# A change to a kernel

A Trainium2 kernel in Tile. Each change is traced through the code before it is run; then its result is given, and at the end why.

## The inputs

From the reference program:

~~~python
D_MODEL = 1024
BATCH = 1
SEQ = 256
DEPTH = 1
GRID_W = 64
CTX_LEN = 256
N_MOD = 6
EPS = 1e-6
MLA_HEADS = 4
MLA_Q_RANK = 256
MLA_KV_RANK = 128
MLA_NOPE = 128
MLA_ROPE = 64
MLA_V = 128
MLA_QK = MLA_NOPE + MLA_ROPE
ROPE_AXIS = MLA_ROPE // 2
ROPE_BASE = 10000.0
Q_BLOCK = 128
ML_HEADS = 4
ML_QK = 64
ML_V = 128
ML_CHUNK = 64
CONV_W = 3
FGATE_BIAS_LO = 3.0
FGATE_BIAS_HI = 6.0
MLA_COLS = MLA_Q_RANK + MLA_KV_RANK + MLA_ROPE
ML_COLS = 2 * ML_HEADS * ML_QK + 2 * ML_HEADS * ML_V + 4 * ML_HEADS
IN_COLS = MLA_COLS + ML_COLS
MIX_WIDTH = MLA_HEADS * MLA_V + ML_HEADS * ML_V
PEER_HEADS = 8
N_KEYS = 128
N_EXPERTS = N_KEYS * N_KEYS
PEER_DK = 256
PEER_DKH = PEER_DK // 2
PEER_TOPK = 16
PEER_BLOCK = 128
DEPTH_2 = 2
HEAD_DIM = 64
N_ATTN_HEADS = 8
ATTN_WIDTH = N_ATTN_HEADS * HEAD_DIM
DILATED_PATTERNS = ((128, 1), (512, 4), (2048, 16))
ROPE_THETA = 10000.0
NEG_INF = -1e30
N_DELTA_HEADS = 4
DELTA_DK = 128
DELTA_DV = 128
DELTA_K_WIDTH = N_DELTA_HEADS * DELTA_DK
def setup_inputs(seed=0):
    out = dict(first_inputs(seed))
    for name, value in second_inputs(seed + 1).items():
        if name != "x":
            out[name + "_2"] = value
    return out
def setup_inputs(seed=0):
    import zlib
    import numpy as np
    out = dict(_drawn_inputs(seed))
    spreads = {}
    factors = {'g_norm1': 8.0,
     'g_cq': 8.0,
     'g_ckv': 8.0,
     'g_qn': 8.0,
     'g_kn': 8.0,
     'b_igate': 64.0,
     'g_mlstm': 51.064,
     'g_norm2': 22.992,
     'ffn_conv_b_2': 26.751,
     'dn_norm_w_2': 8.0,
     'norm_pre_mix_2': 4.618,
     'norm_post_mix_2': 7.254,
     'norm_pre_ffn_2': 5.313,
     'norm_post_ffn_2': 7.549}
    for name, (base, spread) in spreads.items():
        noise = np.random.default_rng([zlib.crc32(name.encode()), seed]).standard_normal(out[name].shape)
        drawn = base * np.exp(spread * noise) if base else spread * noise
        out[name] = __import__('jax').numpy.asarray(drawn.astype(out[name].dtype))
    for name, factor in factors.items():
        out[name] = (out[name] * factor).astype(out[name].dtype)
    return out
~~~

## The kernel

This version passes the check below. Parts that the changes do not touch are left out, as marked.

~~~python
# ... lines 1 to 4 stand in the diff
from concourse import mybir
F32 = mybir.dt.float32
F32R = mybir.dt.float32r
BF = mybir.dt.bfloat16
U32 = mybir.dt.uint32
AF = mybir.ActivationFunctionType
OP = mybir.AluOpType
AX = mybir.AxisListType
PSUM = bass.MemoryType.PSUM
P = 128
D = 1024
T = 256
KD = D // P
# ... lines 18 to 20 left out
ML_H = 4
CH = 32
NB = T // CH
# ... lines 24 to 29 stand in the diff
NFF = FF // P
def consts():
    u = np.arange(P)[:, None]
    s = np.arange(P)[None, :]
    one = np.ones((P, P), np.float32)
    low = (u > s).astype(np.float32)
    upi = (u <= s).astype(np.float32)
    upp = (u < s).astype(np.float32)
    lowi = (u >= s).astype(np.float32)
    c = {}
    c["ident"] = np.eye(P, dtype=np.float32)
    seq = np.concatenate([one, one, one, low, upi, one, upp, one, one, lowi], 1)
    cb = s // CH
    pre_f = (u < CH * cb).astype(np.float32)
    loc_f = ((u >= CH * cb) & (u <= s)).astype(np.float32)
    pre_b = (u >= CH * cb + CH).astype(np.float32)
    loc_b = ((u < CH * cb + CH) & (u >= s)).astype(np.float32)
# ... lines 47 to 59 left out
    c["pm"] = np.concatenate([pm.reshape(P, -1), qm.reshape(P, -1)], 1)
    sel = np.zeros((ML_H, NB, ML_H, 2, P), np.float32)
    for h in range(ML_H):
# ... lines 63 to 65 left out
    c["sel"] = sel.reshape(ML_H * NB, ML_H * 2 * P)
    am = np.zeros((P, 2, 2, 512), np.float32)
    for blk in range(2):
        t = (np.arange(P) + blk * P)[:, None]
# ... lines 70 to 76 stand in the diff
    rows, cols = tt // 64, tt % 64
    cos = np.zeros((P, T)); sin = np.zeros((P, T))
    perm = np.zeros((P, P), np.float32)
    for p in range(P):
        r = p % ROPE
        a = (rows if r < 2 * half else cols).astype(np.float64)
        i = r % (2 * half)
        ang = (a.astype(np.float32) * np.float32(inv[i % half])).astype(np.float64)
        cos[p] = np.cos(ang)
        sin[p] = np.sin(ang) * (-1.0 if i < half else 1.0)
        q = p + half if i < half else p - half
        perm[q, p] = 1.0
    c["rope1"] = np.concatenate([cos, sin], 1).astype(np.float32)
# ... lines 90 to 94 left out
    for p in range(P):
        i = p % HD
        ang = (tt.astype(np.float32) * np.float32(inv[i % hd2])).astype(np.float64)
# ... lines 98 to 120 left out
def host(inp):
# ... lines 122 to 131 left out
    sl = [_fm(w, np.concatenate([r(256, 448), r(384, 448)])), _fm(w, r(0, 256)),
# ... lines 133 to 143 left out
    wp = g["w_pq"][0].reshape(KD, P, 8, 256).transpose(2, 1, 0, 3)
# ... lines 145 to 169 left out
    for l in range(2):
        w = g["w_in_2"][l]
        sl = [_fm(w, c) for c in cols2]
# ... lines 173 to 198 left out
        self.hi, self.lo = hi, lo
# ... lines 200 to 203 left out
class Kern:
    def __init__(self, nc, tc, I, out, dbg=None):
        self.nc, self.tc, self.I, self.out = nc, tc, I, out
        self.dbg = dbg or {}
        self.mods = {}
        self.spool = None
    def bank(self, shape=(P, 512)):
        return self.ps.tile([P, 512], F32, tag="b", name="b")
    def mm3(self, out, L, R, start, stop):
        mm = self.nc.tensor.matmul
        mm(out, L.hi, R.hi, start=start, stop=False, skip_group_check=True)
        mm(out, L.hi, R.lo, start=False, stop=False, skip_group_check=True)
        mm(out, L.lo, R.hi, start=False, stop=stop, skip_group_check=True)
    def mm(self, out, l, r, start=True, stop=True):
        self.nc.tensor.matmul(out, l, r, start=start, stop=stop, skip_group_check=True)
    def split(self, src, shape, hi="act", lo="dve"):
# ... lines 220 to 222 left out
    def split_into(self, dst, src, hi="act", lo="dve"):
        nc = self.nc
        if hi == "act":
            nc.scalar.activation(dst.hi, src, AF.Copy)
        else:
            nc.vector.tensor_copy(dst.hi, src)
        e = nc.vector if lo == "dve" else nc.gpsimd
        e.tensor_tensor(dst.lo, src, dst.hi.bitcast(F32), op=OP.subtract)
# ... lines 231 to 233 left out
    def raw(self, src, n=2048):
        raw = self.wpool.tile([P, 2048], F32, tag="raw", name="raw", bufs=3)
        self.nc.sync.dma_start(raw[:, :n], src)
        return raw[:, :n]
    def wtile(self, n):
        pool, bufs = self.spool or (self.wpool, 2)
        h = pool.tile([P, 1024], F32R, tag="wh", name="wh", bufs=bufs)
        l = pool.tile([P, 1024], F32R, tag="wl", name="wl", bufs=bufs)
        return Split(h, l)[:, :n]
    def wsplit(self, src, n=1024, **kw):
        s = self.wtile(n)
        if len(src.shape) == 3:
            s = s.r("p (k c) -> p k c", k=src.shape[1])
        self.split_into(s, src, **kw)
        return s
    def upmm(self, w, hT, out):
# ... lines 250 to 255 stand in the diff
        n, m = rows.shape
        r = self.S([n, m], name="rc")
        self.nc.scalar.activation(r, rows, AF.Copy)
        for b in range(m // P):
            self.mm(out[:, b * n:(b + 1) * n], r[:, b * P:(b + 1) * P], self.ident[:n, :n])
    def rsqrt_steps(self, src, n, scale):
        a, t, r, q = [self.S([P, n], name="rq") for _ in range(4)]
# ... lines 263 to 284 left out
    def rsqrt_cols(self, src, n, scale):
        g = self.rsqrt_steps(src, n, scale)
        while True:
            try:
                next(g)
            except StopIteration as e:
                return e.value
    def bcast_row(self, out, col, start=True):
        self.mm(out, col.to_broadcast([P, P]), self.ident, start=start)
    def dump(self, name, ap):
        if name in self.dbg:
            if isinstance(ap, list):
                for i in range(4):
                    self.nc.sync.dma_start(self.dbg[name][:, i // 2, i % 2 * 512:(i % 2 + 1) * 512], ap[i])
            else:
                self.nc.sync.dma_start(self.dbg[name], ap)
    def S(self, shape, dt=F32, name="t"):
        n = (2 if dt == BF else 4) * int(np.prod(shape[1:]))
        c = min(c for c in self.classes if n <= c)
        return self.pool.tile(list(shape), dt, tag=f"c{c}", name=name, bufs=self.classes[c])
# ... lines 305 to 309 left out
    def build(self):
        nc, tc, I = self.nc, self.tc, self.I
        with ExitStack() as es:
            cp = self.cp = es.enter_context(tc.tile_pool(name="cp", bufs=1))
            self.vec = cp.tile(list(I["vec"].shape), F32, name="vec")
            self.ident = cp.tile([P, P], F32, name="ident")
# ... lines 316 to 319 left out
            self.half = cp.tile([P, 2], F32, name="half")
            nc.vector.memset(self.half, 0.0)
# ... lines 322 to 324 left out
            nc.vector.memset(self.half[0:64, 0:1], 1.0)
            nc.vector.memset(self.half[64:128, 1:2], 1.0)
            self.rp = es.enter_context(tc.tile_pool(name="rp", bufs=1, side="right", reuse_waits="tile"))
            self.xpool = ExitStack()
            self.x = self.xpool.enter_context(tc.tile_pool(name="xx", bufs=1, side="right")).tile([P, 2, D], F32, name="x")
            self.X = [self.x[:, b, h * 512:(h + 1) * 512] for b in range(2) for h in range(2)]
# ... lines 331 to 338 stand in the diff
    def block1(self):
        nc, tc, I = self.nc, self.tc, self.I
# ... lines 341 to 343 left out
        epool = early.enter_context(tc.tile_pool(name="ep", bufs=1))
        self.pool, self.classes = epool, {128: 8}
        cx = epool.tile([P, 2, D], F32, name="cx")
        nc.sync.dma_start(cx, I["ctx"])
        nc.sync.dma_start(self.ident, I["ident"])
        nc.sync.dma_start(self.vec, I["vec"])
        cc = self.S([P, KD, 2], name="cc")
        nc.sync.dma_start(cc, I["cc"])
        s2 = self.S([P, KD, 2], name="s2")
        nc.scalar.activation(s2, cc, AF.Silu)
        self.s2 = self.cp.tile([P, KD, 32], F32, name="s2p")
# ... lines 355 to 361 left out
        rs = self.rsqrt_cols(ss, 4, 1.0 / D)
        xn = []
# ... lines 364 to 370 stand in the diff
                                       op0=OP.add, op1=OP.mult)
        hT = []
        for c in range(KD):
            pt = self.bank()
            for i in range(4):
                nc.tensor.transpose(pt[:, i * P:(i + 1) * P], xn[i][:, c * P:(c + 1) * P], self.ident)
            h = Split(self.R(dt=F32R), hpool.tile([P, 512], F32R, name=f"hTl{c}"))
            h32 = epool.tile([P, 512], F32, tag="h32", name="h32", bufs=2)
# ... lines 379 to 408 stand in the diff
        proj(sb, 1, LAT, pcq[:, T:])
        ml = {}
        def lane_in():
            wgr = self.S([P, KD, 16], name="wgr")
# ... lines 413 to 415 left out
            wg = self.split(wgr, [P, KD, 16])
            pg = self.bank()
            for k in range(KD):
                self.mm3(pg[:16], wg[:, k], hT[k], k == 0, k == KD - 1)
            gt = self.S([16, 512], name="gt")
            nc.scalar.activation(gt, pg[:16], AF.Copy)
            yield
            pt = self.bank()
            for i in range(4):
                self.mm(pt[:, i * 16:(i + 1) * 16], gt[:, i * P:(i + 1) * P], self.ident[:16, :16])
            gate = self.S([P, 4, 16], name="gate")
            nc.vector.tensor_tensor(gate, pt[:, :64].rearrange("p (a b) -> p a b", a=4),
                                    bg[:, None, :].to_broadcast([P, 4, 16]), op=OP.add)
            yield
            for si, (nm, sl) in enumerate((("k", slice(0, 512)), ("q", LAT))):
                sb = slab(2 + si)
                n = sl.stop - sl.start
                ml[nm] = []
                for f in range(2):
                    pq = self.bank()
                    proj(sb, f, sl, pq[:, :n])
# ... lines 437 to 440 left out
                    nc.scalar.activation(uv, pv, AF.Copy, scale=tap(1))
# ... lines 442 to 445 left out
                    nc.scalar.activation(u, u, AF.Silu)
                    if nm == "q":
# ... lines 448 to 469 stand in the diff
                po = self.bank()
                for f in range(2):
                    proj(sb, f, LAT, po[:, f * T:(f + 1) * T])
                    yield
                nc.scalar.activation(og[:, 2 * hf:2 * hf + 2], po.rearrange("p (f t) -> p f t", f=2), AF.Sigmoid)
            for h in range(ML_H):
                nc.vector.tensor_scalar(og[:, h], og[:, h], self.v("gml", h), None, op0=OP.mult)
            yield
        def lane():
            yield from lane_in()
# ... lines 480 to 492 stand in the diff
                kk = 2 * k2 + k
# ... lines 494 to 501 stand in the diff
            for i in range(4):
                self.bcast_row(pb[:, i * P:(i + 1) * P], mod[:, m0 + hf * 4 + i, 0:1])
            self.nc.scalar.activation(gb[hf], pb, AF.Copy)
# ... lines 505 to 510 stand in the diff
        for i, y in enumerate(ys):
            if post:
                self.mark = nc.scalar.activation(self.S([P, 512], name="jj"), y, AF.Square,
                                                 accum_out=ss[:, i:i + 1])
            t = self.S([P, 512], name="jt")
            nc.vector.tensor_tensor(t, y, row[i % 2], op=OP.mult)
            ts.append(t)
        self.dg = [None, None]
        def total(s, b):
            t = self.S([P, 1], name="jtt")
            nc.vector.tensor_tensor(t, s[:, 2 * b:2 * b + 1], s[:, 2 * b + 1:2 * b + 2], op=OP.add)
            return t
        def chain(b):
            if post:
                t = total(ss, b)
                yield
                rs = yield from self.rsqrt_steps(t, 1, 1.0 / D)
            for hf in range(2):
                xs = self.X[2 * b + hf]
                if post:
                    nc.vector.scalar_tensor_tensor(xs, ts[2 * b + hf], rs, xs, op0=OP.mult, op1=OP.add)
                else:
                    nc.vector.tensor_tensor(xs, ts[2 * b + hf], xs, op=OP.add)
                if out is not None:
                    nc.sync.dma_start(out[b * P:(b + 1) * P, hf * 512:(hf + 1) * 512], xs)
                else:
                    ins = nc.scalar.activation(self.S([P, 512], name="jj"), xs, AF.Square,
                                               accum_out=s2[:, 2 * b + hf:2 * b + hf + 1])
                    if not post:
                        self.mark = ins
                yield
            if out is None:
                t = total(s2, b)
                yield
                rs = yield from self.rsqrt_steps(t, 1, 1.0 / D)
                self.dg[b] = self.S([P, P], name="jdg")
                nc.scalar.activation(self.dg[b], self.ident, AF.Copy, scale=rs)
        self.lanes(chain(0), chain(1))
    def features(self, pair, scale, bias=None):
        nc = self.nc
        out = []
        for c in range(KD):
            pt = self.bank()
            o = slice(0, T)
            for b in range(2):
                self.mm(pt[:, b * P:(b + 1) * P], self.X[2 * b + c // 4][:, c % 4 * P:(c % 4 + 1) * P], self.dg[b])
            h = pair()
            out.append(h)
            if bias is None:
                nc.scalar.activation(h.hi, pt[:, o], AF.Copy, scale=scale[:, c:c + 1])
                nc.vector.scalar_tensor_tensor(h.lo, pt[:, o], scale[:, c:c + 1], h.hi.bitcast(F32),
                                               op0=OP.mult, op1=OP.subtract)
            else:
                h32 = self.S([P, T], name="h32")
                nc.scalar.activation(h.hi, pt[:, o], AF.Identity, bias=bias[:, c:c + 1], scale=scale[:, c:c + 1])
# ... lines 566 to 572 stand in the diff
        a2 = pool.tile([P, KD], F32, name="a2")
        nc.vector.scalar_tensor_tensor(a2, self.mods[2][:, 0:8, 0], 1.0, self.v("g2", 0, 8), op0=OP.add, op1=OP.mult)
        sbq = self.raw(I["w_pq"][0]).rearrange("p (k c) -> p k c", k=KD)
        pre = self.wsplit(sbq[:, :, 0:P])
# ... lines 577 to 583 stand in the diff
        for i in range(4):
            nc.sync.dma_start(xs[:, i * 512:(i + 1) * 512], self.X[i])
        nt.close()
        self.xpool.close()
        acc = [self.bank() for _ in range(4)]
        IJW = [pool.tile([P, T], F32, name=n) for n in ("It", "Jt", "Wt", "nJt", "nWt")]
# ... lines 590 to 595 left out
        def up(j, slab, lo):
            w = self.wsplit(slab[:, (j % 2) * D:(j % 2 + 1) * D], lo=lo).r("p (k c) -> p k c", k=KD)
            return self.upmm(w, hT, self.bank()[:, :T])
        def first():
            for j in range(NJ1):
                if j % 2 == 0:
                    sb = self.raw(I["eu"][j // 2])
                pa = up(j, sb, "dve" if j % 4 == 3 else "pool")
# ... lines 604 to 609 left out
        def second():
            for hp in range(16):
                if hp == 0:
                    sb, w = sbq, pre
                else:
                    if hp % 2 == 0:
                        sb = self.raw(I["w_pq"][hp // 2]).rearrange("p (k c) -> p k c", k=KD)
# ... lines 617 to 639 left out
        K1 = lambda shape, dt: pool.tile(shape, dt, tag="k2", name="k1", bufs=6)
# ... lines 641 to 645 left out
        for t0 in range(0, T, 4):
            n, m = t0 // 32, t0 // 4 % 8
            j = NJ1 + n
            if m == 0:
                if j % 2 == 0:
                    sb = self.raw(I["eu"][j // 2])
# ... lines 652 to 659 left out
            oi = pool.tile(B, F32, tag="k2", name="ohi", bufs=6)
            oj = pool.tile(B, F32, tag="k2", name="ohj", bufs=6)
# ... lines 662 to 667 left out
            nc.scalar.activation(oj[:, 3], oj[:, 3], AF.Relu, scale=IJW[4][:, t0 + 3:t0 + 4],
                                 bias=IJW[2][:, t0 + 3:t0 + 4])
# ... lines 670 to 679 left out
        for j in range(NJ1, NKEY):
            if j in early:
                pa = early[j]
            else:
                if j % 2 == 0:
                    sb = self.raw(I["eu"][j // 2])
# ... lines 686 to 692 left out
        for j in range(NKEY):
            if j % 2 == 0:
                sb = self.raw(I["ev"][:, j * D:(j + 2) * D])
# ... lines 696 to 699 left out
            for i in range(4):
                b, hf = divmod(i, 2)
# ... lines 702 to 716 left out
    def choose(self, tp, SV, SI, IJW):
# ... lines 718 to 720 left out
        for b in range(2):
# ... lines 722 to 761 left out
            pt = self.bank()
# ... lines 763 to 769 left out
    def glanes(self, *gens):
        gens = list(gens)
        while gens:
            for g in list(gens):
                try:
                    next(g)
                except StopIteration:
                    gens.remove(g)
            yield
    def lanes(self, *gens):
        for _ in self.glanes(*gens):
            pass
    def pipe(self, units, depth=1):
        live = []
# ... lines 784 to 793 left out
    def ada(self, part, b0):
        for _ in self.ada_steps(part):
            pass
        return self.mods[part]
    def ada_steps(self, part):
        nc = self.nc
        pa = self.bank()
        for k in range(KD):
            wa = self.raw(self.I["w_ada"][part, k])
            for j in range(4):
                nc.tensor.matmul(pa[32 * j:32 * j + 32], self.s2[:, k], wa[:, j * 512:(j + 1) * 512],
                                 start=(k == 0), stop=(k == KD - 1), tile_position=(0, 32 * j),
                                 skip_group_check=True)
            yield
        rows = self.cp.tile([P, 512], F32, tag="arow", name="arow")
        nc.scalar.activation(rows, pa, AF.Copy)
        pt = self.bank()
        for q in range(4):
            nc.tensor.transpose(pt[:, q * P:(q + 1) * P], rows[:, q * P:(q + 1) * P], self.ident)
        mod = self.cp.tile([P, 16, 2], F32, name=f"mod{part}")
        pv = pt.rearrange("p (q j r) -> p j q r", q=4, j=4)
        bias = self.v("b_ada", part * 16, 16).rearrange("p (j q) -> p j q", j=4)
        mv = mod.rearrange("p (j q) c -> p j q c", j=4)
        for c in range(2):
            nc.vector.tensor_tensor(mv[:, :, :, c], pv[:, :, :, c], bias, op=OP.add)
        self.mods[part] = mod
        yield
    def decays(self, gate):
        nc, I = self.nc, self.I
        mseq = self.S([P, 14 * P], name="mseq")
        nc.sync.dma_start(mseq, I["mseq"])
        pm = self.S([P, 12 * NB], name="pm")
        nc.sync.dma_start(pm, I["pm"])
        selr = self.S([ML_H * NB, ML_H * 2 * P], name="selr")
# ... lines 828 to 837 stand in the diff
        nc.vector.scalar_tensor_tensor(t[0], z, -1.0, z, op0=OP.mult, op1=OP.min)
        nc.scalar.activation(t[1], t[0], AF.Exp)
        nc.vector.tensor_scalar(t[2], t[1], 1.0, None, op0=OP.add)
        nc.scalar.activation(t[3], t[2], AF.Ln)
        nc.vector.scalar_tensor_tensor(t[4], t[2], -1.0, t[1], op0=OP.add, op1=OP.subtract)
        nc.vector.reciprocal(t[5], t[2])
        nc.vector.tensor_tensor(t[4], t[4], t[5], op=OP.mult)
# ... lines 845 to 851 stand in the diff
        pl = self.bank()
        one = self.ones
        B3 = [P, ML_H, NB]
        fl = lambda x: x.rearrange("p h b -> p (h b)")
        for d in range(2):
            hs = slice(d * 4, d * 4 + 4)
            m1 = pm[:, d * 4 * NB:(d + 1) * 4 * NB].rearrange("p (u b) -> p u b", b=NB)
            m2 = pm[:, 8 * NB + d * 2 * NB:8 * NB + (d + 1) * 2 * NB].rearrange("p (u b) -> p u b", b=NB)
            l1 = self.S([P, 4, ML_H, NB], name="l1")
            l2 = self.S([P, 2, ML_H, NB], name="l2")
            l3 = self.S([P, 4, ML_H, NB], name="l3")
            for ub in range(4):
                nc.vector.tensor_tensor(l1[:, ub], lf[:, ub, hs, None].to_broadcast(B3),
                                        m1[:, ub, None, :].to_broadcast(B3), op=OP.mult)
                nc.vector.tensor_copy(l3[:, ub], ig[:, ub, hs, None].to_broadcast(B3))
# ... lines 867 to 872 stand in the diff
                jobs.append((l3[:, ub], self.ident, ub * P))
            if d == 0:
# ... lines 875 to 890 left out
            r[d] = self.split(pr, [ML_H * NB, 512])
            pre = mseq[:, (10 + 2 * d) * P:(11 + 2 * d) * P]
            loc = mseq[:, (11 + 2 * d) * P:(12 + 2 * d) * P]
            for blk in range(2):
                o = ((d * 2 + blk) * 2) * 4
                ubs = [0, 1] + ([2] if d == 0 and blk == 1 else []) + ([3] if d == 1 and blk == 0 else [])
                for i, ub in enumerate(ubs):
                    self.mm(pl[:, o:o + 4], one, lf[:, ub, hs], start=(i == 0), stop=False)
                self.mm(pl[:, o:o + 4], pre, lf[:, 2 + blk, hs], start=False)
# ... lines 900 to 906 stand in the diff
        hsq, hs, PTs = {}, {}, {}
        def unit(h, blk):
            b0 = (h % 2) * 64
            hd = slice(b0, b0 + 64)
            tq = slice(blk * P, (blk + 1) * P)
# ... lines 912 to 918 left out
            for d in range(2):
                Dp = self.bank()
                l = sel[:, h, blk]
                self.mm(Dp, l, r[d].hi, start=True, stop=False)
                self.mm(Dp, l, r[d].lo, start=False, stop=True)
                Dm = self.S([P, 512], name="Dm")
                nc.vector.tensor_tensor_reduce(Dm, Dp, am[:, d * 2 + blk], scale=1.0,
# ... lines 926 to 929 left out
            nc.vector.tensor_tensor(tiny[:, 2:4], tiny[:, 0:2], preloc[:, :, blk, 1, h], op=OP.subtract)
# ... lines 931 to 952 left out
            for d in range(2):
                for sc in range(4):
                    self.mm(ph[:, :T], vS[:, sc, h * P:(h + 1) * P], PT[d][:, sc], n == 0, n == 7)
                    n += 1
            t = self.R((P, 2, T))
            hsq[h], hs[h] = t[:, 0], t[:, 1]
# ... lines 959 to 976 stand in the diff
        dg = self.S([P, P], name="dg")
        nc.scalar.activation(dg, self.ident, AF.Copy, scale=col)
        pt = self.bank()
        for sc in range(n):
            self.mm(pt[:, sc * P:(sc + 1) * P], Pm[:, sc * P:(sc + 1) * P], dg)
        pv = pt[:, :n * P].rearrange("p (s t) -> p s t", s=n)
        if alt:
            nc.vector.tensor_copy(dst[:, :, tq], pv)
        else:
            nc.scalar.activation(dst[:, :, tq], pv, AF.Copy)
# ... lines 987 to 994 left out
    def mla(self, pkv, pkr, pcq, mix):
        nc, I = self.nc, self.I
# ... lines 997 to 1005 left out
        nc.scalar.activation(sq, pkv, AF.Square)
        sqq = self.S([P, 512], name="sqq")
        nc.scalar.activation(sqq, pcq, AF.Square)
        ckv = self.S([P, 512], name="ckv")
        nc.scalar.activation(ckv, pkv, AF.Copy, scale=self.v("gckv"))
        cq = self.S([P, 2, T], name="cq")
        for f in range(2):
            nc.scalar.activation(cq[:, f], pcq[:, f * T:(f + 1) * T], AF.Copy, scale=self.v("gcq", f))
        kr = self.S([P, 512], name="kr")
        nc.scalar.activation(kr, pkr, AF.Copy, scale=self.v("kn", 1))
        krsq = self.S([P, 512], name="krsq")
        nc.scalar.activation(krsq, pkr, AF.Square)
        pss = self.bank()
        for i in range(4):
            self.mm(pss[:, i:i + 1], sq[:, i * P:(i + 1) * P], self.ones[:, 0:1])
        for blk in range(2):
# ... lines 1022 to 1029 stand in the diff
        nc.vector.tensor_tensor(ckv, pb, ckv, op=OP.mult)
        pb2 = self.bank()
        for i in range(2):
            self.bcast_row(pb2[:, i * P:(i + 1) * P], rq[:, i:i + 1])
# ... lines 1034 to 1042 left out
        wk = self.wsplit(wukv[:, :512], 512)
        for h in range(MLA_H):
            pk = self.bank()
            self.mm3(pk, wk[:, h * P:(h + 1) * P], ckvS, True, True)
            k = self.S([P, 512], name="mk")
            nc.vector.tensor_scalar(k, pk, self.v("kn", 0), None, op0=OP.mult)
# ... lines 1049 to 1056 stand in the diff
        nc.scalar.activation(ssr, pssk[:, 16:20], AF.Copy)
        ssk = self.S([P, 4, 4], name="ssk")
        nc.vector.tensor_tensor(ssk, pssk[:, :16].rearrange("p (h i) -> p h i", h=4),
                                ssr[:, None, :].to_broadcast([P, 4, 4]), op=OP.add)
        rkk = self.rsqrt_cols(ssk.rearrange("p h i -> p (h i)"), 16, 1.0 / QK)
# ... lines 1062 to 1064 left out
        for f in range(6):
            if f % 2 == 0:
                wq = self.wsplit(wuq[:, :, f * P:(f + 2) * P], 512)
            pq = self.bank()
            for k in range(2):
                self.mm3(pq[:, :T], wq[:, k, (f % 2) * P:(f % 2 + 1) * P], cqS[:, k], k == 0, k == 1)
# ... lines 1071 to 1073 left out
            q = self.S([P, T], name="mq")
            qS.append(q)
            if f < 4:
# ... lines 1077 to 1086 stand in the diff
                o = pssq[:, h * 2 + blk:h * 2 + blk + 1]
                ts = slice(blk * P, (blk + 1) * P)
                self.mm(o, qsq[h][:, ts], self.ones[:, 0:1], stop=False)
                self.mm(o, qsq[4 + h // 2][:, ts], self.half[:, h % 2:h % 2 + 1], start=False)
        rqq = self.rsqrt_cols(pssq[:, :8], 8, 1.0 / QK)
        nc.vector.tensor_scalar(rqq, rqq, float(QK) ** -0.5, None, op0=OP.mult)
        yield
        wv = self.wsplit(wukv[:, 512:], 512)
        vS = self.S([P, 4, 512], name="mv")
        for i in range(4):
            pv = self.bank()
            self.mm3(pv, ckvS[:, i * P:(i + 1) * P], wv, True, True)
            nc.scalar.activation(vS[:, i], pv, AF.Copy)
        yield
        PTs, rkbs = {}, {}
        def unit(h, blk):
            hd = slice((h % 2) * 64, (h % 2) * 64 + 64)
            tq = slice(blk * P, (blk + 1) * P)
            if blk == 0:
                pb = self.bank()
                for i in range(4):
                    self.bcast_row(pb[:, i * P:(i + 1) * P], rkk[:, h * 4 + i:h * 4 + i + 1])
# ... lines 1109 to 1133 left out
        yield from self.pipe([unit(h, blk) for h in range(MLA_H) for blk in range(2)])
# ... lines 1135 to 1137 left out
    def block2(self, ys):
        nc, tc, I = self.nc, self.tc, self.I
        st = ExitStack()
        self.pool = st.enter_context(tc.tile_pool(name="b2", bufs=1, reuse_waits="tile"))
        self.classes = {128: 40, 512: 8, 1024: 46, 2048: 28, 4096: 3}
        row, post = self.gb, False
        K = self.K = {}
        for l in range(2):
            self.vec2 = self.pool.tile(list(I[f"vec2{l}"].shape), F32, tag="vec2", name="vec2", bufs=2)
            nc.sync.dma_start(self.vec2, I[f"vec2{l}"])
            ys = self.mixer(l, ys, row, post)
            row, post = self.post_row(l, 0), True
            ys = self.ffn(l, ys, row)
            row = self.post_row(l, 1)
# ... lines 1152 to 1162 left out
    def mixer(self, l, ys, row, post):
        nc, tc, I = self.nc, self.tc, self.I
        def slab(i, k=KD):
            return self.raw(I[f"wi{l}"][i]).rearrange("p (k c) -> p k c", k=k)
        sb0 = slab(0)
# ... lines 1168 to 1173 left out
        hT = self.features(lambda: self.SS([P, T], "h"), self.v2("npm", 0, 8))
        def proj(sb, f, out, w=None):
            if w is None:
                w = self.wsplit(sb[:, :, f * P:(f + 1) * P], lo="pool" if f else "dve")
            self.upmm(w, hT, out)
# ... lines 1179 to 1182 left out
        pt = self.bank()
        for b in range(2):
            self.mm(pt[:, b * 8:(b + 1) * 8], gt[:, b * P:(b + 1) * P], self.ident[:8, :8])
        gate = self.S([P, 2, 8], name="gate")
        nc.vector.tensor_copy(gate.rearrange("p b c -> p (b c)"), pt[:, :16])
        c, late, mix = [], [], [None] * 8
        zg = self.S([P, DH, T], name="zg")
        out = []
        def lane():
            for si in range(6):
                sb = slab(si) if si else sb0
                for f in range(2):
                    i = si * 2 + f
                    pq = self.bank()
                    with tc.issue_after(self.mark.ins):
                        proj(sb, f, pq[:, :T], None if i else pre)
                    u = self.S([P, T], name="u")
                    nc.scalar.activation(u, pq[:, :T], AF.Copy, scale=self.v2("dc", 36 + i))
                    for j in range(1, 4):
                        nc.vector.scalar_tensor_tensor(u[:, j:], pq[:, :T - j], self.v2("dc", 12 * (3 - j) + i),
                                                       u[:, j:], op0=OP.mult, op1=OP.add)
                    late.append(u)
                    if i >= 5:
                        with tc.issue_after(self.last_exp.ins):
                            for u in late:
                                nc.scalar.activation(u, u, AF.Silu)
                        c.extend(late)
                        late.clear()
                    yield
            for si in range(2):
                sb = slab(6 + si)
                pz = self.bank()
                for f in range(2):
                    proj(sb, f, pz[:, f * T:(f + 1) * T])
                    yield
                nc.scalar.activation(zg[:, 2 * si:2 * si + 2], pz.rearrange("p (f t) -> p f t", f=2), AF.Silu)
            nc.vector.tensor_scalar(zg, zg, self.v2("dn"), None, op0=OP.mult)
            yield from self.attn(l, hT, slab, proj, mix, out)
        self.lanes(lane(), self.delta(c, gate, zg, mix))
        for k2 in range(2, 4):
# ... lines 1223 to 1225 left out
    def project(self, l, k2, mix, out):
        sb = self.raw(self.I[f"wo{l}"][k2]).rearrange("p (k c) -> p k c", k=2)
        for k in range(2):
            w = self.wsplit(sb[:, k])
            kk = 2 * k2 + k
            for i in range(4):
                b, hf = divmod(i, 2)
                self.mm3(out[i], mix[kk][:, b * P:(b + 1) * P], w[:, hf * 512:(hf + 1) * 512], kk == 0, kk == 7)
            yield
    def attn(self, l, hT, slab, proj, mix, out):
# ... lines 1236 to 1241 left out
        for hf in range(2):
            sb = slab(12 + hf, 4)
            for k2 in range(2):
                w = self.wsplit(sb[:, 2 * k2:2 * k2 + 2])
                for b in range(2):
                    for k in range(2):
                        kk = hf * 4 + k2 * 2 + k
# ... lines 1249 to 1252 left out
        def heads(g):
            pend = None
            for si in (g, 2 + g):
                sb = slab(8 + si)
# ... lines 1257 to 1268 left out
        def unit(pr, blk):
# ... lines 1270 to 1288 left out
            pt = self.bank()
# ... lines 1290 to 1312 left out
        yield from self.pipe([unit(pr, blk) for pr in range(2) for blk in range(2)], 2)
        out.extend(self.bank() for _ in range(4))
        yield from self.glanes(self.pipe([unit(pr, blk) for pr in range(2, 4) for blk in range(2)], 2),
                               self.project(l, 0, mix, out))
        yield from self.project(l, 1, mix, out)
    def delta(self, c, gate, zg, mix):
# ... lines 1319 to 1322 left out
        W = lambda n, s=[P, 4, P]: self.S(s, name=n)
# ... lines 1324 to 1357 left out
        dec, decT = [], []
# ... lines 1359 to 1374 left out
        pss = self.bank()
# ... lines 1376 to 1380 left out
        pc = self.bank()
        self.row_cols(pc, pss[:8, :T])
        rs = self.rsqrt_cols(pc[:, :16], 16, 1.0).rearrange("p (b i) -> p b i", b=2)
        yield
        for h in range(4):
            pb = self.bank()
# ... lines 1387 to 1413 left out
        for b in range(2):
            pt = self.bank()
# ... lines 1416 to 1440 left out
        pb = self.bank()
# ... lines 1442 to 1487 left out
        R = W("dR")
# ... lines 1489 to 1510 left out
        pss = self.bank()
        for h in range(4):
            self.row_sums(pss, h, 4, sq[h // 2][:, h % 2])
        pc = self.bank()
# ... lines 1515 to 1517 left out
        for i in range(2):
            pb = self.bank()
# ... lines 1520 to 1527 left out
    def ffn(self, l, ys, row):
        nc, I = self.nc, self.I
        def slab(f):
            return self.raw(I[f"fi{l}"][f]).rearrange("p (k g c) -> p k g c", k=KD, g=2)
        sb0 = slab(0)
# ... lines 1533 to 1535 left out
        hT = self.features(lambda: self.SS([P, T], "h"), self.v2("npf", 0, 8))
        def up(f):
            sb = slab(f) if f else sb0
# ... lines 1539 to 1557 left out
        acc = []
        def down(f, a):
# ... lines 1560 to 1562 left out
            for i in range(4):
                b, hf = divmod(i, 2)
# ... lines 1565 to 1575 left out
def kernel(**inputs):
# ... lines 1577 to 1580 left out
    I = {k: nc.dram_tensor("in_" + k, v.shape, mybir.dt.from_np(v.dtype), kind="ExternalInput").ap()
# ... lines 1582 to 1587 left out
~~~

## The check

Each version is built for the chip and then run in the instruction-level simulator with its race detector on. The run must end, and the outputs must be finite and agree with the reference within bounds. A version can fail by a data race, a semaphore race, a deadlock, NaN or inf, wrong values, a read of memory that it has not written, or a refusal by the build. The simulator fills memory that was never written with NaN and refuses most reads of bytes that still belong to an earlier tile. Tile gives a tile its slot at its first write; tiles of one tag take their slots in the order in which the code first writes them, while other ready work may be reordered; a deadlock over slots is found when the kernel is built.

## Change 1, to the kernel above

~~~diff
--- before.py
+++ after.py
@@ -1,4 +1,5 @@
 from contextlib import ExitStack
+import ml_dtypes
 import numpy as np
 import concourse.bass as bass
 import concourse.tile as tile
@@ -24,6 +25,7 @@
 PH, NKEY, TOPK = 8, 128, 16
 NJ1 = 48
 LAG = 3
+WARM = 40
 AH, HD = 8, 64
 DH = 4
 FF = 2816
@@ -70,7 +72,7 @@
         k = np.arange(T)[None, :]
         am[:, 0, blk, T:] = np.where(k <= t, 0.0, NEG)
         am[:, 1, blk, T:] = np.where(k >= t, 0.0, NEG)
-    c["amask"] = am.reshape(P, -1)
+    c["amask"] = am.reshape(P, -1).astype(ml_dtypes.bfloat16)
     half = ROPE // 4
     inv = (10000.0 ** (-np.arange(half, dtype=np.float64) * (2.0 / (2 * half))))
     tt = np.arange(T)
@@ -250,6 +252,10 @@
         for k in range(KD):
             self.mm3(out, w[:, k], hT[k], k == 0, k == KD - 1)
         return out
+    def warm(self, n):
+        pw = self.bank()
+        for _ in range(n):
+            self.mm(pw[:, :P], self.ident, self.ident)
     def row_sums(self, out, i, n, t):
         self.mm(out[:n, :t.shape[1]], self.pick[:, 7 - i:7 - i + n], t, start=(i == 0), stop=(i == n - 1))
     def row_cols(self, out, rows):
@@ -331,8 +337,7 @@
             nc.sync.dma_start(self.x, I["x"])
             self.ps = es.enter_context(tc.tile_pool(name="ps", bufs=8, space=PSUM, reuse_waits="tile"))
             self.wpool = es.enter_context(tc.tile_pool(name="wp", bufs=2, reuse_waits="tile"))
-            ys = self.block1()
-            acc = self.peer(ys)
+            acc = self.peer(*self.block1())
             self.block2(acc)
     def R(self, shape=(P, 512), dt=F32):
         return self.rp.tile(list(shape), dt, tag="r", name="r", bufs=8)
@@ -364,7 +369,14 @@
         for i in range(4):
             xn.append(epool.tile([P, D], F32, name=f"xn{i}"))
             nc.vector.tensor_scalar(xn[i], src[i], rs[:, i:i + 1], None, op0=OP.mult)
-        mod = self.ada(0, 16)
+        steps = self.ada_steps(0)
+        for _ in range(6):
+            next(steps)
+        sb0 = self.raw(I["w1"][0]).rearrange("p (k c) -> p k c", k=KD)
+        w0 = [self.wsplit(sb0[:, :, f * P:(f + 1) * P], lo="pool" if f else "dve") for f in range(2)]
+        for _ in steps:
+            pass
+        mod = self.mods[0]
         a1 = self.S([P, KD, 2], name="a1")
         nc.vector.scalar_tensor_tensor(a1, mod[:, 8:16], 1.0,
                                        self.v("g1", 0, 8)[:, :, None].to_broadcast([P, KD, 2]),
@@ -379,30 +391,28 @@
             for sg in range(2):
                 col = 1 - sg
                 o = slice(sg * T, (sg + 1) * T)
-                nc.scalar.activation(h.hi[:, o], pt[:, o], AF.Identity, bias=mod[:, c, col:col + 1],
+                nc.scalar.activation(h32[:, o], pt[:, o], AF.Identity, bias=mod[:, c, col:col + 1],
                                      scale=a1[:, c, col:col + 1])
-                nc.vector.tensor_scalar(h32[:, o], pt[:, o], a1[:, c, col:col + 1], mod[:, c, col:col + 1],
-                                        op0=OP.mult, op1=OP.add)
-            nc.vector.tensor_tensor(h.lo, h32, h.hi.bitcast(F32), op=OP.subtract)
+            self.split_into(h, h32, hi="dve" if c % 2 else "act")
             hT.append(h)
             if "hT" in self.dbg:
                 nc.sync.dma_start(self.dbg["hT"][:, c], h32)
         early.close()
         b1 = ExitStack()
         self.pool = b1.enter_context(tc.tile_pool(name="b1", bufs=1, reuse_waits="tile"))
-        self.classes = {128: 28, 512: 6, 1024: 12, 2048: 16, 4096: 8, 8192: 5}
+        self.classes = {128: 36, 512: 6, 1024: 18, 2048: 16, 4096: 8, 8192: 4}
         LAT = slice(T, 512)
-        def proj(slab, f, sl, out):
-            w = self.wsplit(slab[:, :, f * P:(f + 1) * P])
+        def proj(slab, f, sl, out, w=None):
+            if w is None:
+                w = self.wsplit(slab[:, :, f * P:(f + 1) * P])
             for k in range(KD):
                 self.mm3(out, w[:, k], hT[k][:, sl], k == 0, k == KD - 1)
         def slab(i, k=KD):
             return self.raw(I["w1"][i]).rearrange("p (k c) -> p k c", k=k)
         mix = self.SS([P, 8, T], "mix")
-        sb = slab(0)
         pkv, pkr = self.bank(), self.bank()
-        proj(sb, 0, slice(0, 512), pkv)
-        proj(sb, 1, slice(0, 512), pkr)
+        proj(None, 0, slice(0, 512), pkv, w0[0])
+        proj(None, 1, slice(0, 512), pkr, w0[1])
         sb = slab(1)
         pcq = self.bank()
         proj(sb, 0, LAT, pcq[:, :T])
@@ -448,22 +458,24 @@
                         nc.vector.tensor_scalar(u, u, 0.125, None, op0=OP.mult)
                     ml[nm].append(u)
                     yield
-            vS = ml["v"] = self.S([P, 4, 512], name="vS")
-            pvs = [self.bank() for _ in range(4)]
-            for hf in range(2):
-                sb = slab(4 + hf, 4)
-                for k2 in range(2):
-                    w = self.wsplit(sb[:, 2 * k2:2 * k2 + 2])
-                    for i in range(4):
-                        for k in range(2):
-                            kk = hf * 4 + k2 * 2 + k
-                            self.mm3(pvs[i], hT[kk][:, i * P:(i + 1) * P], w[:, k], kk == 0, kk == KD - 1)
-                    yield
-            for i in range(4):
-                nc.scalar.activation(vS[:, i], pvs[i], AF.Copy)
-            yield
-            ml["dec"] = self.decays(gate)
-            yield
+            def values():
+                vS = ml["v"] = self.S([P, 4, 512], name="vS")
+                pvs = [self.bank() for _ in range(4)]
+                for hf in range(2):
+                    sb = slab(4 + hf, 4)
+                    for k2 in range(2):
+                        w = self.wsplit(sb[:, 2 * k2:2 * k2 + 2])
+                        for i in range(4):
+                            for k in range(2):
+                                kk = hf * 4 + k2 * 2 + k
+                                self.mm3(pvs[i], hT[kk][:, i * P:(i + 1) * P], w[:, k], kk == 0, kk == KD - 1)
+                        yield
+                for i in range(4):
+                    nc.scalar.activation(vS[:, i], pvs[i], AF.Copy)
+                yield
+            def forget():
+                ml["dec"] = yield from self.decays(gate)
+            yield from self.glanes(forget(), values())
             og = ml["og"] = self.S([P, ML_H, T], name="og")
             for hf in range(2):
                 sb = slab(6 + hf)
@@ -480,13 +492,15 @@
             H.close()
             late = ExitStack()
             self.lp = late.enter_context(tc.tile_pool(name="lp", bufs=1, side="right", reuse_waits="tile"))
-            yield from self.glanes(self.mlstm(ml, mix), self.ada_steps(1), self.ada_steps(2))
+            yield from self.mlstm(ml, mix, half)
             late.close()
-        self.lanes(self.mla(pkv, pkr, pcq, mix), lane())
-        self.dump("mixh", mix.hi.bitcast(F32))
-        self.dump("mixl", mix.lo.bitcast(F32))
-        ys = [self.bank() for _ in range(4)]
-        for k2 in range(4):
+        def ada():
+            for part in (1, 2):
+                for _ in self.ada_steps(part):
+                    yield
+                    yield
+        ys = []
+        def project(k2):
             sb = self.raw(I["w_out"][k2]).rearrange("p (k c) -> p k c", k=2)
             for k in range(2):
                 w = self.wsplit(sb[:, k])
@@ -494,8 +508,20 @@
                 for i in range(4):
                     b, hf = divmod(i, 2)
                     self.mm3(ys[i], mix[:, kk, b * P:(b + 1) * P], w[:, hf * 512:(hf + 1) * 512], kk == 0, kk == 7)
+                yield
+        def half():
+            ys.extend(self.bank() for _ in range(4))
+            yield from project(0)
+            yield from project(1)
+        self.lanes(self.mla(pkv, pkr, pcq, mix), lane(), ada())
+        self.dump("mixh", mix.hi.bitcast(F32))
+        self.dump("mixl", mix.lo.bitcast(F32))
+        gb = self.row(self.mods[1], 0, [self.R() for _ in range(2)])
+        for k2 in (2, 3):
+            for _ in project(k2):
+                pass
         b1.close()
-        return ys
+        return ys, gb
     def row(self, mod, m0, gb):
         for hf in range(2):
             pb = self.bank()
@@ -505,6 +531,8 @@
         return gb
     def join(self, ys, row, post, out=None):
         nc = self.nc
+        if out is None:
+            self.warm(WARM)
         ss = self.S([P, 4], name="jss")
         s2 = self.S([P, 4], name="js2")
         ts = []
@@ -566,7 +594,7 @@
                 nc.vector.tensor_scalar(h32, pt[:, o], scale[:, c:c + 1], bias[:, c:c + 1], op0=OP.mult, op1=OP.add)
                 nc.vector.tensor_tensor(h.lo, h32, h.hi.bitcast(F32), op=OP.subtract)
         return out
-    def peer(self, ys):
+    def peer(self, ys, gb):
         nc, tc, I = self.nc, self.tc, self.I
         st = ExitStack()
         pool = st.enter_context(tc.tile_pool(name="pe", bufs=1, reuse_waits="tile"))
@@ -577,7 +605,7 @@
         nt = ExitStack()
         self.pool = nt.enter_context(tc.tile_pool(name="nt", bufs=1, side="right", reuse_waits="tile"))
         self.classes = {128: 20, 512: 2, 1024: 2, 2048: 7}
-        self.join(ys, self.row(self.mods[1], 0, [self.S([P, 512], name="gb") for _ in range(2)]), False)
+        self.join(ys, gb, False)
         self.dump("x1", self.x)
         hT = self.features(self.pair, a2, self.mods[1][:, 8:16, 0])
         xs = nc.dram_tensor("x_wait", [P, 2 * D], F32).ap()
@@ -828,10 +856,8 @@
         nc.sync.dma_start(selr, I["sel"])
         sel = self.S([ML_H * NB, ML_H, 2, P], F32R, name="sel")
         nc.vector.tensor_copy(sel.rearrange("p h b t -> p (h b t)"), selr)
-        amr = self.S([P, 4, 512], name="amr")
-        nc.sync.dma_start(amr, I["amask"].rearrange("p (a b) -> p a b", a=4))
         am = self.S([P, 4, 512], BF, name="am")
-        nc.gpsimd.tensor_copy(am, amr)
+        nc.sync.dma_start(am, I["amask"].rearrange("p (a b) -> p a b", a=4))
         z = gate[:, :, 8:16]
         sh = [P, 4, 8]
         t = [self.S(sh, name="lf") for i in range(6)]
@@ -845,7 +871,7 @@
         nc.vector.tensor_tensor(t[3], t[3], t[4], op=OP.subtract)
         lf = self.S(sh, name="lfr")
         nc.vector.scalar_tensor_tensor(lf, z, 0.0, t[3], op0=OP.min, op1=OP.subtract)
-        self.dump("lf", lf)
+        yield
         ig = gate[:, :, 0:8]
         r = {}
         preloc = self.S([P, 2, 2, 2, ML_H], name="preloc")
@@ -867,6 +893,7 @@
             for ub in range(2):
                 nc.vector.tensor_tensor(l2[:, ub], lf[:, 2 + ub, hs, None].to_broadcast(B3),
                                         m2[:, ub, None, :].to_broadcast(B3), op=OP.mult)
+            yield
             pr = self.bank()[:ML_H * NB]
             jobs = []
             for ub in range(4):
@@ -900,7 +927,7 @@
                 self.mm(pl[:, o + 4:o + 8], loc, lf[:, 2 + blk, hs])
         nc.vector.tensor_copy(preloc.rearrange("p a b c h -> p (a b c h)"), pl[:, :32])
         return r, preloc, sel, am
-    def mlstm(self, ml, mix):
+    def mlstm(self, ml, mix, half):
         nc = self.nc
         qS, kS, vS, og = ml["q"], ml["k"], ml["v"], ml["og"]
         r, preloc, sel, am = ml["dec"]
@@ -959,18 +986,22 @@
             nc.scalar.activation(hsq[h], ph[:, :T], AF.Square)
             nc.vector.tensor_tensor(hs[h], ph[:, :T], og[:, h], op=OP.mult)
         yield from self.pipe([unit(h, blk) for h in range(ML_H) for blk in range(2)])
-        pss = self.bank()
-        for h in range(ML_H):
-            self.row_sums(pss, h, 4, hsq[h])
-        pc = self.bank()
-        self.row_cols(pc, pss[:4, :T])
-        rs = self.rsqrt_cols(pc[:, :8], 8, 1.0 / 128)
-        for h in range(ML_H):
-            pb = self.bank()
-            for b in range(2):
-                self.bcast_row(pb[:, b * P:(b + 1) * P], rs[:, b * 4 + h:b * 4 + h + 1])
-            nc.vector.tensor_tensor(hs[h], pb[:, :T], hs[h], op=OP.mult)
-            self.split_into(mix[:, 4 + h], hs[h])
+        def tail():
+            pss = self.bank()
+            for h in range(ML_H):
+                self.row_sums(pss, h, 4, hsq[h])
+            yield
+            pc = self.bank()
+            self.row_cols(pc, pss[:4, :T])
+            rs = self.rsqrt_cols(pc[:, :8], 8, 1.0 / 128)
+            yield
+            for h in range(ML_H):
+                pb = self.bank()
+                for b in range(2):
+                    self.bcast_row(pb[:, b * P:(b + 1) * P], rs[:, b * 4 + h:b * 4 + h + 1])
+                nc.vector.tensor_tensor(hs[h], pb[:, :T], hs[h], op=OP.mult)
+                self.split_into(mix[:, 4 + h], hs[h])
+        yield from self.glanes(tail(), half())
     def transpose_scaled(self, Pm, col, dst, tq, alt=False):
         nc = self.nc
         n = Pm.shape[1] // P
@@ -1022,8 +1053,10 @@
             for f in range(2):
                 self.mm(pss[:, 4 + blk:5 + blk], sqq[:, f * T + blk * P:f * T + (blk + 1) * P], self.ones[:, 0:1],
                         start=(f == 0), stop=(f == 1))
+        yield
         rk = self.rsqrt_cols(pss[:, :4], 4, 1.0 / 128)
         rq = self.rsqrt_cols(pss[:, 4:6], 2, 1.0 / 256)
+        yield
         pb = self.bank()
         for i in range(4):
             self.bcast_row(pb[:, i * P:(i + 1) * P], rk[:, i:i + 1])
@@ -1049,8 +1082,11 @@
             kS.append(k)
             sk = self.S([P, 512], name="sk")
             nc.scalar.activation(sk, pk, AF.Square)
+            if h % 2:
+                yield
             for i in range(4):
                 self.mm(pssk[:, h * 4 + i:h * 4 + i + 1], sk[:, i * P:(i + 1) * P], self.ones[:, 0:1])
+        yield
         for i in range(4):
             self.mm(pssk[:, 16 + i:17 + i], krsq[:, i * P:(i + 1) * P], self.half[:, 0:1])
         ssr = self.S([P, 4], name="ssr")
@@ -1077,10 +1113,11 @@
                 nc.vector.tensor_scalar(q, pq[:, :T], self.v("qn", 0), None, op0=OP.mult)
             else:
                 nc.vector.tensor_scalar(q, pq[:, :T], self.v("qn", 1), None, op0=OP.mult)
-            if f == 3:
+            if f % 2:
                 yield
         for f in (4, 5):
             self.rope(qS[f], T, rope, perm)
+        yield
         pssq = self.bank()
         for h in range(MLA_H):
             for blk in range(2):
~~~

### Trace

1. Hunks in diff order.
   - `amask` becomes bf16 on the host. `warm` takes one bank and writes `pw[:, :P]`. `build` unpacks two results.
   - The head of block 1 drives `ada_steps(0)` by hand. It loads `sb0` and splits `w0` (tags `raw`, `wh`, `wl`).
   - `h32` is now written by ScalarE alone, and `split_into` makes hi and lo.
   - Classes: 128 goes 28→36, 1024 goes 12→18, 8192 goes 5→4. `proj` gains `w`.
   - `values` and `forget` interleave. `ada` becomes a third lane. `project` and `half` start the output product inside `mlstm`. `gb` moves to tag `r`.
   - `join` calls `warm`. `decays` becomes a generator and loses `amr`. `mlstm` gains `tail`. `mla` gains yields.

2. `amask`. `am` was `gpsimd.tensor_copy(am, amr)` from fp32, and is now a DMA of bf16 into `am = self.S([P, 4, 512], BF)`. Is there a cast on a sync queue? The Trainium skill's DMA page ties casts to the GpSimd queue. Here the source dtype follows `mybir.dt.from_np(v.dtype)`, so both sides are bf16 unless the left-out host lines convert. No printed line converts.

3. `ada_steps(0)`. Six `next` calls issue k=0..5. Then `sb0` is loaded, two `wsplit` calls fill both `wh` and both `wl` slots, and k=6, 7 and the tail follow. ada uses no `wh`. `raw` has 3 slots; `sb0` is finished by the two splits. The next reader of `w0` is `proj(None, 0, ..., w0[0])`, before any further `wsplit` in the printed lines. `for _ in steps` runs the assignment to `self.mods[0]` before `mod = self.mods[0]` reads it. GpSimd's part, `dst.lo = src - hi`, is SBUF only, so legal.

4. `h32`. Both halves (`sg`=0 and 1, columns 0–255 and 256–511) are written from `pt` by ScalarE. Then `split_into(h, h32, ...)` reads all 512 columns. hi comes from ScalarE or VectorE, lo from VectorE. `h.hi + h.lo` again represents `h32`, and now hi derives from the same value. Closed.

5. Space. Old class sum: 3584 + 3072 + 12288 + 32768 + 32768 + 40960 = 125440 B. New: 4608 + 3072 + 18432 + 32768 + 32768 + 32768 = 124416 B. The pool shrinks by 1024 B.

6. Are four 8192 slots enough? Users visible: `mseq` (14·128·4 = 7168 B), `mv`, `ml["v"]`, and mix hi and lo (8·256·4 each). That is five, and `amr` is gone. A slot is taken at first write. The round count from the printed yields follows. Lane: gate work 1–2, k 3–4, q 5–6, `forget`/`values` from 7. `mseq` is loaded in round 7 and last read in `decays` for d=1, round 10. mla: `mv` in round 11, pipe from 12, so mix is first written after that. With `mseq` gone, `mv`, `ml["v"]` and the two mix tiles make four. Left-out mla yields only move mix later. It fits exactly.

7. Banks, 8 slots.
   - mla reads `pkv`, `pkr` and `pcq` before its first yield, so those three end in round 1. `pss` lives to round 2. `pa` of part 1 lives about rounds 1–17.
   - Rounds 7–11: `pvs` 4, `pa` 1, `pl` 1 (first written in round 9, read by the `preloc` copy in round 10), `pr` transient 1. mla in those rounds has `pq`, rope's bank, `pssq` or `pv`, each finished inside one round; the most in code order is 7, or 8 if one more is held in a left-out line.
   - Later: `po` 1, `pa` 1, plus mla's pipe. In `mlstm` the old code held two `pa` banks, the new one holds one.
   - Tail: `ys` 4, `pa` 1, `pss` 1, `pc` 1 = 7.

8. `raw`, 3 slots. `ada` now takes `wa` while the lane holds `sb`. Is that a cycle? Take round 7, and suppose that `wa` lacks a slot. The release is `values` with k2=1. It needs `wh`, `wl` and a bank, and ada holds none of the first two and one bank. It does not need `wa`, and other ready work may pass a blocked load. `wk` now stays in one `wh` slot over the `h % 2` yield, leaving one for the lane's `w`, which is consumed in its own step. `wq` is used for f even and odd before the `f % 2` yield. No cycle in the printed lines.

9. Smaller classes. In the printed lines the 512 class holds `gate`, `pm`, `l1`, `l2`, `l3` = 5 of 6; d=1's three follow the last use of d=0's. In the 2048 class `sk` of h=1 is held over one yield; a visible count near 15 of 16 in round 4 is formed partly from left-out lines, and its releases precede further first writes.

10. Is mix 0–3 written before `half` reads it? `half` runs after `mlstm`'s eight-unit pipe, which starts at round 18; mla's eight-unit pipe starts near 12. The units' yield counts are left out, so the order rests on this six-round lead and on two `d` passes per mlstm unit against one score per mla unit. `project(2)` and `project(3)` follow `lanes`, after `tail`'s writes of 4–7.

11. Accumulation. Each `ys[i]` has its own bank; kk runs 0..7 over `project(0)`, `(1)`, `(2)`, `(3)`, with start only at kk=0. The Trainium skill's PSUM page clears bits per bank and quadrant, so `pss`, `pc` and `pa` in other banks do not disturb it. In `pssk` every column is one matmul with start and stop, so cleared bits lose no sum.

12. Names. `half` and `project` are defined before `self.lanes(...)` runs the closures. `decays` returns its tuple through `yield from`, and `ml["dec"]` is set before `mlstm` reads it. `self.mods[1]` exists once `lanes` has drained `ada`, and `row` follows.

13. `gb` in tag `r`: eight slots, hT's eight freed after the og projections, `hs` 4 + `gb` 2 = 6. `gb` lives past `b1.close()` because `rp` stays open, and `join` reads it before `features`.

14. `warm`. `pw` is written 40 times by TensorE, with `self.ident` loaded long before. `ys` 4 + 1 banks. Nobody reads `pw`, and the writes are on one engine in order. No value changes.

15. Weighing. No printed line yields a certain fault. The riskiest new access is `half`'s read of `mix[:, 0..3]`, closed as far as shown by `yield from self.pipe(...)` standing before `self.glanes(tail(), half())`, with mla ahead. Next come the `raw` slots, where the releases do not depend on `wa`. The forecast is a pass, with slot deadlock or an early mix read as the remaining risk.

Verdict before the run: it passes the check (chance of passing: 77 in 100).

### Result

The version passed the check.

## Why change 1 passed

A near version deadlocked:

~~~text
DeadlockException: Deadlock detected!
Tile wh_1215 (needed by I-1217, InstActivation from kernel.py::226) is waiting for a slot of tag 'wh' (without tag= or offset=, a tile's tag is its name) of pool 'wp' (bufs=2); all of that tag's slots are held by wh_1156, wh_1190.
Tile qsq_1093 (needed by I-1094, InstActivation from kernel.py::1102) is waiting for a slot of tag 'c1024' of pool 'b1' (bufs=12); all of that tag's slots are held by mq_1003, mq_1014, mq_1084, mq_904, mq_915, qsq_1001, qsq_1012, qsq_1082, qsq_902, qsq_913, u_681, u_746.
[cut]
~~~

From that version to this one (the hunks that bear on the fault; 10 others are left out):

~~~diff
--- before.py
+++ after.py
@@ -396,5 +401,5 @@
         b1 = ExitStack()
         self.pool = b1.enter_context(tc.tile_pool(name="b1", bufs=1, reuse_waits="tile"))
-        self.classes = {128: 28, 512: 6, 1024: 12, 2048: 16, 4096: 8, 8192: 5}
+        self.classes = {128: 36, 512: 6, 1024: 18, 2048: 16, 4096: 8, 8192: 4}
         LAT = slice(T, 512)
         def proj(slab, f, sl, out, w=None):
~~~

The place most likely to break is the 1024-byte class of pool `b1`. New yields in `mla` (`if f % 2: yield` and the earlier ones) move its query loop beside the lane, after the lane's `u` tiles for q. At six `f` the loop writes six `mq` (`[P, T]` fp32, 1024 B) and six `qsq`. The `mq` serve the later score units. The `qsq` serve the `pssq` matmuls after the loop.

The near version kept `1024: 12`. Its message lists all twelve slots: five `mq`, five `qsq`, and `u_681`, `u_746`, likely `ml["q"]`. `qsq_1093`, the sixth, waits. The listed `mq` and `qsq` are read for the last time after it in program order. The `u` tiles wait for `mlstm`, which the lane reaches only after the weight splits of `values` and `og`, and `wh_1215` also waits. The rest of the cycle is cut. So at least 6 + 6 + 2 = 14 tiles are wanted at once, more than 12, and `1024: 18` holds them.

In the kernel before change 1, the only printed yield in that loop was `if f == 3`, so the query loop likely finished before the q `u` tiles were written, and twelve sufficed. Code and message give the rule: a tag's simultaneously live tiles must fit its slots. The deadlock arises while building, so nothing reaches a chip.

The trace in hindsight. The deciding check was never made: step 9 counts the 512 and 2048 classes, and step 5 prices the 1024 class (12288 to 18432 B) without asking what needs the six extra slots. Step 6's rounds would have shown it: the q `u` tiles come in rounds 5 and 6, the `f` loop, counted from the printed yields alone, in rounds 6 to 8. Step 8 looked for a slot cycle at `raw` and `wh`, not at `c1024`; the near version's message names `wh` and `c1024`. Step 15 kept a slot deadlock as remaining risk without naming that class. Steps 7, 8, 9 and 10 rest partly on left-out lines, and step 10's lead on a guess about yields. The pass settles the build's slot doubts and the early mix read in the simulator only.

To carry over. When added yields move one generator's loop beside another's long-lived tiles, recount every shared slot class, including the one whose count the change raises, as the tiles alive at once against its slots.
